# Rebalancing of copies and weight negations between VectorE and ScalarE, and an earlier normalised evacuation of the first key bank

A Trainium2 kernel in Tile, reviewed for correctness before it was run.

## The reference

~~~python
import jax, jax.numpy as jnp
from jax import lax
import numpy as np
D_MODEL = 1024
BATCH = 1
SEQ = 512
DEPTH = 1
CHUNK = 64
QUERY_BLOCK = 128
HEAD_DIM = 64
SB_HEADS = 8
RW_HEADS = 8
BRANCH_WIDTH = 512
N_BRANCHES = 2
DECAY_LORA = 64
ICLR_LORA = 64
GATE_LORA = 160
D_FF = 2816
CONV_WIDTH = 3
NORM_EPS = 1e-6
GN_EPS = 64e-5
SB_COLS = 3 * BRANCH_WIDTH
RW_COLS = 3 * BRANCH_WIDTH + DECAY_LORA + ICLR_LORA + GATE_LORA
GATE_COLS = N_BRANCHES * D_MODEL
IN_COLS = SB_COLS + RW_COLS + GATE_COLS
kernel_name = "stickbreak_rwkv7_gated_hybrid"
def rmsnorm(x, g):
    x32 = x.astype(jnp.float32)
    y = x32 * lax.rsqrt(jnp.mean(x32 * x32, axis=-1, keepdims=True) + NORM_EPS) * g
    return y.astype(x.dtype)
def stick_breaking_attention(q, k, v):
    seq, dh = q.shape[2], q.shape[3]
    scale = dh ** -0.5
    outs = []
    for blk in range(seq // QUERY_BLOCK):
        q0 = blk * QUERY_BLOCK
        q1 = q0 + QUERY_BLOCK
        qb = q[:, :, q0:q1]
        kb = k[:, :, :q1]
        vb = v[:, :, :q1]
        z = jnp.einsum('bhqd,bhkd->bhqk', qb, kb) * scale
        t_pos = q0 + jnp.arange(QUERY_BLOCK)
        s_pos = jnp.arange(q1)
        strict = s_pos[None, :] < t_pos[:, None]
        log_keep = jnp.where(strict, jax.nn.log_sigmoid(-z), 0.0)
        after = lax.cumsum(log_keep, axis=3, reverse=True) - log_keep
        weights = jnp.where(strict, jnp.exp(jax.nn.log_sigmoid(z) + after), 0.0)
        outs.append(jnp.einsum('bhqk,bhkd->bhqd', weights, vb))
    return jnp.concatenate(outs, axis=2)
def token_shift(p, mu):
    prev = jnp.pad(p, ((0, 0), (1, 0), (0, 0)))[:, :-1]
    return p + (prev - p) * mu
def rwkv7_recurrence(r, w, k, v, a, b):
    bsz, _, h, n = r.shape
    def step(state, inp):
        r_t, w_t, k_t, v_t, a_t, b_t = inp
        sa = jnp.einsum('bhvk,bhk->bhv', state, a_t)
        state = (state * w_t[:, :, None, :] + sa[..., None] * b_t[:, :, None, :]
                 + v_t[..., None] * k_t[:, :, None, :])
        y = jnp.einsum('bhvk,bhk->bhv', state, r_t)
        return state, y
    xs = tuple(jnp.moveaxis(t, 1, 0) for t in (r, w, k, v, a, b))
    s0 = jnp.zeros((bsz, h, n, n), jnp.float32)
    _, ys = lax.scan(step, s0, xs)
    return jnp.moveaxis(ys, 0, 1)
def causal_depthwise_conv(u, w, bias):
    c = u.shape[-1]
    y = lax.conv_general_dilated(
        u, w[:, None, :].astype(u.dtype), window_strides=(1,),
        padding=[(CONV_WIDTH - 1, 0)], dimension_numbers=('NWC', 'WIO', 'NWC'),
        feature_group_count=c)
    return y + bias
def hybrid_layer(x, attn_norm_g, w_in, q_norm_g, k_norm_g, rwkv_shift_mu, decay_base, decay_up,
                 iclr_base, iclr_up, out_gate_up, key_k, key_a, bonus_rk, group_norm_w,
                 group_norm_b, branch_gate_b, w_branch, w_out, ffn_norm_g, w_ffn_up,
                 ffn_conv_w, ffn_conv_b, w_ffn_down):
    bsz, seq, _ = x.shape
    f32 = jnp.float32
    heads = lambda t: t.reshape(bsz, seq, -1, HEAD_DIM)
    h = rmsnorm(x, attn_norm_g)
    proj = h @ w_in
    p_sb, p_rw, p_gate = jnp.split(proj, [SB_COLS, SB_COLS + RW_COLS], axis=-1)
    q_sb, k_sb, v_sb = jnp.split(p_sb, 3, axis=-1)
    q_sb = rmsnorm(heads(q_sb), q_norm_g).astype(f32).transpose(0, 2, 1, 3)
    k_sb = rmsnorm(heads(k_sb), k_norm_g).astype(f32).transpose(0, 2, 1, 3)
    v_sb = heads(v_sb).astype(f32).transpose(0, 2, 1, 3)
    o_sb = stick_breaking_attention(q_sb, k_sb, v_sb)
    o_sb = o_sb.transpose(0, 2, 1, 3).reshape(bsz, seq, BRANCH_WIDTH).astype(x.dtype)
    xs = token_shift(p_rw, rwkv_shift_mu).astype(f32)
    c1 = BRANCH_WIDTH
    offs = [c1, 2 * c1, 3 * c1, 3 * c1 + DECAY_LORA, 3 * c1 + DECAY_LORA + ICLR_LORA]
    r, k, v, w_lo, a_lo, g_lo = jnp.split(xs, offs, axis=-1)
    w_log = -jax.nn.softplus(-(decay_base + jnp.tanh(w_lo) @ decay_up)) - 0.5
    decay = jnp.exp(-jnp.exp(w_log))
    iclr = jax.nn.sigmoid(iclr_base + a_lo @ iclr_up)
    gate = jax.nn.sigmoid(g_lo) @ out_gate_up
    kk = heads(k * key_k)
    kk = kk / jnp.maximum(jnp.linalg.norm(kk, axis=-1, keepdims=True), 1e-12)
    k = k * (1.0 + (iclr - 1.0) * key_a)
    rh, wh, kh, vh, ah = heads(r), heads(decay), heads(k), heads(v), heads(iclr)
    y = rwkv7_recurrence(rh, wh, kh, vh, -kk, kk * ah)
    mu = jnp.mean(y, axis=-1, keepdims=True)
    var = jnp.mean(jnp.square(y - mu), axis=-1, keepdims=True)
    y = ((y - mu) * lax.rsqrt(var + GN_EPS)).reshape(bsz, seq, BRANCH_WIDTH)
    y = y * group_norm_w + group_norm_b
    bonus = jnp.sum(rh * kh * bonus_rk, axis=-1, keepdims=True) * vh
    o_rw = ((y + bonus.reshape(bsz, seq, BRANCH_WIDTH)) * gate).astype(x.dtype)
    branches = jnp.stack([o_sb, o_rw], axis=2)
    up = jnp.einsum('bsnc,ncd->bsnd', branches, w_branch)
    gates = jax.nn.sigmoid(p_gate.reshape(bsz, seq, N_BRANCHES, D_MODEL) + branch_gate_b)
    mixed = jnp.sum(gates * up, axis=2)
    x = x + mixed @ w_out
    h2 = rmsnorm(x, ffn_norm_g)
    u = causal_depthwise_conv(h2 @ w_ffn_up, ffn_conv_w, ffn_conv_b)
    u_gate, u_val = jnp.split(u, 2, axis=-1)
    x = x + (jax.nn.silu(u_gate) * u_val) @ w_ffn_down
    return x
def setup_inputs(seed: int = 0) -> dict:
    key = jax.random.key(seed)
    ks = jax.random.split(key, 26)
    L = DEPTH
    def nrm(k, shape, scale):
        return scale * jax.random.normal(k, shape, jnp.float32)
    def gain(k, shape):
        return 1.0 + 0.02 * jax.random.normal(k, shape, jnp.float32)
    return {
        "x": jax.random.normal(ks[0], (BATCH, SEQ, D_MODEL), jnp.float32),
        "attn_norm_g": gain(ks[1], (L, D_MODEL)),
        "w_in": nrm(ks[2], (L, D_MODEL, IN_COLS), D_MODEL ** -0.5),
        "q_norm_g": gain(ks[3], (L, HEAD_DIM)),
        "k_norm_g": gain(ks[4], (L, HEAD_DIM)),
        "rwkv_shift_mu": jax.random.uniform(ks[5], (L, RW_COLS), jnp.float32),
        "decay_base": jax.random.uniform(ks[6], (L, BRANCH_WIDTH), jnp.float32, minval=-6.0, maxval=1.0),
        "decay_up": nrm(ks[7], (L, DECAY_LORA, BRANCH_WIDTH), 0.5 * DECAY_LORA ** -0.5),
        "iclr_base": jax.random.uniform(ks[8], (L, BRANCH_WIDTH), jnp.float32, minval=-1.0, maxval=1.0),
        "iclr_up": nrm(ks[9], (L, ICLR_LORA, BRANCH_WIDTH), 0.5 * ICLR_LORA ** -0.5),
        "out_gate_up": nrm(ks[10], (L, GATE_LORA, BRANCH_WIDTH), GATE_LORA ** -0.5),
        "key_k": 0.85 + 0.02 * jax.random.normal(ks[11], (L, BRANCH_WIDTH), jnp.float32),
        "key_a": gain(ks[12], (L, BRANCH_WIDTH)),
        "bonus_rk": nrm(ks[13], (L, RW_HEADS, HEAD_DIM), 0.1),
        "group_norm_w": gain(ks[14], (L, BRANCH_WIDTH)),
        "group_norm_b": nrm(ks[15], (L, BRANCH_WIDTH), 0.02),
        "branch_gate_b": nrm(ks[16], (L, N_BRANCHES, D_MODEL), 0.02),
        "w_branch": nrm(ks[17], (L, N_BRANCHES, BRANCH_WIDTH, D_MODEL), BRANCH_WIDTH ** -0.5),
        "w_out": nrm(ks[18], (L, D_MODEL, D_MODEL), D_MODEL ** -0.5),
        "ffn_norm_g": gain(ks[19], (L, D_MODEL)),
        "w_ffn_up": nrm(ks[20], (L, D_MODEL, 2 * D_FF), D_MODEL ** -0.5),
        "ffn_conv_w": nrm(ks[21], (L, CONV_WIDTH, 2 * D_FF), CONV_WIDTH ** -0.5),
        "ffn_conv_b": nrm(ks[22], (L, 2 * D_FF), 0.02),
        "w_ffn_down": nrm(ks[23], (L, D_FF, D_MODEL), D_FF ** -0.5),
    }
def reference(x, attn_norm_g, w_in, q_norm_g, k_norm_g, rwkv_shift_mu, decay_base, decay_up,
              iclr_base, iclr_up, out_gate_up, key_k, key_a, bonus_rk, group_norm_w,
              group_norm_b, branch_gate_b, w_branch, w_out, ffn_norm_g, w_ffn_up,
              ffn_conv_w, ffn_conv_b, w_ffn_down):
    for layer in range(DEPTH):
        x = hybrid_layer(
            x, attn_norm_g[layer], w_in[layer], q_norm_g[layer], k_norm_g[layer],
            rwkv_shift_mu[layer], decay_base[layer], decay_up[layer], iclr_base[layer],
            iclr_up[layer], out_gate_up[layer], key_k[layer], key_a[layer], bonus_rk[layer],
            group_norm_w[layer], group_norm_b[layer], branch_gate_b[layer], w_branch[layer],
            w_out[layer], ffn_norm_g[layer], w_ffn_up[layer], ffn_conv_w[layer],
            ffn_conv_b[layer], w_ffn_down[layer])
    return x
_drawn_inputs = setup_inputs
def setup_inputs(seed=0):
    import zlib
    import numpy as np
    out = dict(_drawn_inputs(seed))
    spreads = {}
    factors = {'attn_norm_g': 3.549,
     'q_norm_g': 200.0,
     'k_norm_g': 200.0,
     'decay_up': 7.688,
     'key_k': 200.0,
     'key_a': 8.0,
     'group_norm_w': 185.15,
     'group_norm_b': 191.933,
     'branch_gate_b': 8.0,
     'ffn_norm_g': 21.847,
     'ffn_conv_b': 22.493}
    for name, (base, spread) in spreads.items():
        noise = np.random.default_rng([zlib.crc32(name.encode()), seed]).standard_normal(out[name].shape)
        drawn = base * np.exp(spread * noise) if base else spread * noise
        out[name] = __import__('jax').numpy.asarray(drawn.astype(out[name].dtype))
    for name, factor in factors.items():
        out[name] = (out[name] * factor).astype(out[name].dtype)
    return out
~~~

## The kernel before

This version passed the check below.

Parts that the change does not touch are left out, as marked.

~~~python
import math
from contextlib import ExitStack
import concourse.bass as bass
import concourse.tile as tile
from concourse import mybir
from concourse._compat import with_exitstack
F32 = mybir.dt.float32
F32R = mybir.dt.float32r
BF16 = mybir.dt.bfloat16
AF = mybir.ActivationFunctionType
ALU = mybir.AluOpType
PSUM = bass.MemoryType.PSUM
DRAM = bass.MemoryType.DRAM
P = 128
D = 1024
T = 512
KT = D // P
BW = 512
DFF = 2816
NFF = DFF // P
SBC = 3 * BW
RWC = 3 * BW + 64 + 64 + 160
GOFF = SBC + RWC
CH = 64
NC = T // CH
GAM = math.exp(-0.5)
NORM_EPS = 1e-6
GN_EPS = 64e-5
NEG = -1.0e30
_SPEC = [("ag", 8), ("fg", 8), ("mu", 15), ("db", 4), ("ib", 4), ("keyk", 4), ("keya", 4), ("rk", 4),
         ("gw", 4), ("gb", 4), ("bg", 16), ("qg", 1), ("kg", 1),
         ("cw0", 44), ("cw1", 44), ("cw2", 44), ("cb", 44)]
VOFF = {}
# ... lines 34 to 37 left out
NVEC = _o
NVEC1 = VOFF["cw0"]
_ORDER = mybir.DependencyInfo(mybir.DependencyClass.NoSync, mybir.DependencyReason.DATA)
SET_LE = "natural_log_exp_and_others"
SET_SG = "sigmoid_and_others"
SET_SI = "silu_and_others"
@with_exitstack
def hybrid_block(ctx: ExitStack, tc: tile.TileContext, xT, w_in, vecs, decay_up, iclr_up, out_gate_up,
                 w_branch, w_out, w_up, w_down, out):
    nc = tc.nc
    V, A, G, PE = nc.vector, nc.scalar, nc.gpsimd, nc.tensor
    state = {"load": None, "members": [], "funcs": ()}
    def load_set(name, funcs):
        ld = A.preload_act_table_set(name)
        for m in state["members"]:
            tc.add_manual_dep(ld.ins, m.name, _ORDER, reason="table set order")
        state["load"], state["members"], state["funcs"] = ld, [], funcs
    def act(o, i, func, **kw):
        ins = A.activation(o, i, func, **kw)
        if func in (AF.Exp, AF.Ln, AF.Sigmoid, AF.Tanh, AF.Silu):
            assert func in state["funcs"], func
            tc.add_manual_dep(ins.ins, state["load"].ins.name, _ORDER, reason="table set order")
            state["members"].append(ins.ins)
        return ins
    load_set(SET_LE, (AF.Exp, AF.Ln))
    def f(ap):
        return ap.bitcast(F32)
    cpool = ctx.enter_context(tc.tile_pool(name="const", bufs=1))
    keep = ctx.enter_context(tc.tile_pool(name="keep", bufs=1))
    wpool = ctx.enter_context(tc.tile_pool(name="w", bufs=2))
    dram = ctx.enter_context(tc.tile_pool(name="dram", bufs=2, space=DRAM))
    gdram = ctx.enter_context(tc.tile_pool(name="gdram", bufs=1, space=DRAM))
    psd = ctx.enter_context(tc.tile_pool(name="psd", bufs=2, space=PSUM))
    vec = cpool.tile([P, NVEC1], F32, name="vec")
    none_ = cpool.tile([P, P], F32R, name="none")
    eps_n = cpool.tile([P, 1], F32, name="eps_n")
    V.memset(eps_n, NORM_EPS)
    def vcol(n, i=0, w=1):
        o = VOFF[n] + i
        return vec[:, o : o + w] if o < NVEC1 else state["vec2"][:, o - NVEC1 : o - NVEC1 + w]
    def after(ins, other):
        tc.add_manual_dep(ins.ins, other.ins.name, _ORDER, reason="order")
    def load_w(src, nk):
        raw = wpool.tile([P, KT, P], F32, tag="wraw", name="wraw")
        nc.sync.dma_start(raw[:, 0:nk], src.rearrange("(k p) c -> p k c", p=P))
        hi = wpool.tile([P, KT, P], F32R, tag="whi", name="whi")
        after(A.copy(hi[:, 0:nk], raw[:, 0:nk]), state["last"])
        w = (hi, [], raw)
        for _ in range(1 if nk <= 4 else 2):
            load_w2(w, nk)
        return w
    def load_w2(w, nk=KT):
        hi, los, raw = w
        k0 = 4 * len(los)
        n = min(4, nk - k0)
        lo = wpool.tile([P, 4, P], F32R, tag="wlo", name="wlo", bufs=4)
        if state.get("dma"):
            state["neg"] = state.get("neg", 0) + 1
            if state["neg"] <= 18 or k0:
                V.tensor_scalar(lo[:, 0:n], f(hi[:, k0 : k0 + n]), -1.0, None, op0=ALU.mult)
            else:
                A.mul(lo[:, 0:n], f(hi[:, k0 : k0 + n]), -1.0)
            G.dma_start(lo[:, 0:n], raw[:, k0 : k0 + n], accum_op=ALU.add)
        else:
            V.tensor_tensor(lo[:, 0:n], raw[:, k0 : k0 + n], f(hi[:, k0 : k0 + n]), op=ALU.subtract)
        los.append(lo)
    def split(hi, lo, src):
        A.copy(hi, src)
        V.tensor_tensor(lo, src, f(hi), op=ALU.subtract)
    def mm1(ps, w, k, act, first, last):
        (ah, al), hi, lo = act, w[0][:, k], w[1][k // 4][:, k % 4]
        PE.matmul(ps, hi, ah, start=first, stop=False)
        PE.matmul(ps, hi, al, start=False, stop=False)
        PE.matmul(ps, lo, ah, start=False, stop=last)
    def mm3(ps, w, acts, first=True, last=True):
        for k, act_ in enumerate(acts):
            mm1(ps, w, k, act_, first and k == 0, last and k == len(acts) - 1)
    def bank(pool=None, tag="pd"):
        return (pool or psd).tile([P, T], F32, tag=tag, name=tag)
    hhi = keep.tile([P, KT, T], F32R, tag="hhi", name="hhi")
    hlo = keep.tile([P, KT, T], F32R, tag="hlo", name="hlo")
    h_acts = [(hhi[:, k], hlo[:, k]) for k in range(KT)]
    def f32r_pair(pool, tag):
        if tag == "wt":
            return tuple(pool.tile([P, T], F32R, tag=tag, name=tag + x, bufs=2) for x in "hl")
        return tuple(pool.tile([P, T], F32R, tag=tag + x, name=tag + x) for x in "hl")
    def blk2(ps, mat, hi, lo):
        PE.matmul(ps, mat, hi, start=True, stop=False)
        PE.matmul(ps, mat, lo, start=False, stop=True)
# ... lines 127 to 136 left out
    lup = [cpool.tile([P, BW], F32R, name=f"lup{j}") for j in range(2)]
    wl2 = [cpool.tile([P, T], F32R, name=f"wl2_{j}") for j in range(2)]
    ogu = f32r_pair(cpool, "ogu")
    gl0 = f32r_pair(cpool, "gl0")
    gl1 = cpool.tile([96, T], F32R, name="gl1")
    ogu1 = cpool.tile([96, BW], F32R, name="ogu1")
    TT = cpool.tile([P, NC, CH], F32, name="TT")
    XA = cpool.tile([P, NC, CH], F32, name="XA")
    wl1 = [cpool.tile([P, T], F32R, name=f"wl1_{j}") for j in range(2)]
    klo = [cpool.tile([P, T], F32R, name=f"klo{h}") for h in range(2)]
# ... lines 147 to 149 left out
    U1 = cpool.tile([P, NC, CH // 2], F32, name="U1")
# ... lines 151 to 153 left out
    psr = ph1.enter_context(tc.tile_pool(name="psr", bufs=3, space=PSUM))
    psz = ph1.enter_context(tc.tile_pool(name="psz", bufs=2, space=PSUM))
    pso = ph1.enter_context(tc.tile_pool(name="pso", bufs=1, space=PSUM))
    with tc.tile_pool(name="p0", bufs=1) as p0, \
            tc.manual_schedule(engines={mybir.EngineType.PE, mybir.EngineType.SP}):
        xt = p0.tile([P, KT, T], F32, name="xt")
        xv = xT.rearrange("(k p) t -> p k t", p=P)
        def wtiles():
            raw = wpool.tile([P, KT, P], F32, tag="wraw", name="wraw")
            return wpool.tile([P, KT, P], F32R, tag="whi", name="whi"), [], raw
        def wdma(w, c0, k0, k1):
            nc.sync.dma_start(w[2][:, k0:k1], w_in[k0 * P : k1 * P, c0 : c0 + P].rearrange("(k p) c -> p k c", p=P))
        w0, w1 = wtiles(), wtiles()
        w2 = tuple(p0.tile([P, KT, P], d, name=f"w2{x}") for x, d in (("h", F32R), ("l", F32R), ("r", F32)))
# ... lines 168 to 178 left out
        lraw = [p0.tile([P, BW], F32, name=f"lraw{j}") for j in range(2)]
# ... lines 180 to 182 left out
        tmpc = p0.tile([P, P], F32, name="tmpc")
        V.memset(tmpc, -1.0)
        V.tensor_copy(none_, tmpc)
        pl0, pn, pk0, pr0 = bank(psr, "pr"), bank(psr, "pr"), bank(), bank()
        rs = bank(psz, "pz")
        sq = {}
        def first(w, ps, k, part):
            PE.matmul(ps, w[0][:, k], h_acts[k][part], start=(k + part == 0), stop=False)
        def second(w, ps, k):
            lo = w[1][k // 4][:, k % 4] if isinstance(w[1], list) else w[1][:, k]
            PE.matmul(ps, lo, hhi[:, k], start=False, stop=(k == KT - 1))
        LAG = 3
        for k in range(KT):
            if k % 4 == 0:
                A.copy(w0[0][:, k : k + 4], w0[2][:, k : k + 4])
            act(hhi[:, k], xt[:, k], AF.Identity, scale=vcol("ag", k))
            V.scalar_tensor_tensor(hlo[:, k], xt[:, k], vcol("ag", k), f(hhi[:, k]), op0=ALU.mult, op1=ALU.subtract)
            for part in range(2):
                first(w0, pl0, k, part)
            sq[k] = p0.tile([P, T], F32, name=f"sq{k}")
# ... lines 203 to 205 left out
            if k % 4 == 3:
                A.copy(w1[0][:, k - 3 : k + 1], w1[2][:, k - 3 : k + 1])
            if k >= LAG:
                for part in range(2):
                    first(w1, pk0, k - LAG, part)
            if k % 4 == 3:
                PE.matmul(pn, f(none_), sq[k & 4], start=(k == 3), stop=(k == 7))
        for w in (w0, w1):
            load_w2(w)
            load_w2(w)
        for k in range(KT - LAG, KT):
            for part in range(2):
                first(w1, pk0, k, part)
        for k in range(KT):
            second(w0, pl0, k)
            second(w1, pk0, k)
        def first_parts(w, other):
            for k in (0, 4):
                after(A.copy(w[0][:, k : k + 4], w[2][:, k : k + 4]), other)
        def second_parts(w, other):
            for k in (0, 4):
                after(A.mul(w[1][:, k : k + 4], f(w[0][:, k : k + 4]), -1.0), other)
                G.dma_start(w[1][:, k : k + 4], w[2][:, k : k + 4], accum_op=ALU.add)
        mu1 = cpool.tile([P, 15], F32, name="mu1")
        V.tensor_scalar(mu1, vcol("mu", 0, 15), -1.0, 1.0, op0=ALU.mult, op1=ALU.add)
        wal = p0.tile([P, T], F32, name="wal")
        first_parts(w2, sql)
        second_parts(w2, sql)
        act(rs, pn, AF.Ln, scale=-1.0 / D, bias=eps_n)
        act(rs, rs, AF.Exp, scale=-0.5)
        rss = keep.tile([P, T], F32, tag="rs", name="rss")
        A.copy(rss, rs)
        for k in range(KT):
            xn = p0.tile([P, T], F32, tag="xn", name="xn", bufs=3)
            V.scalar_tensor_tensor(xn, xt[:, k], vcol("ag", k), rs, op0=ALU.mult, op1=ALU.mult)
            state["last"] = A.copy(hhi[:, k], xn)
            (V if k % 2 else G).tensor_tensor(hlo[:, k], xn, f(hhi[:, k]), op=ALU.subtract)
            if k == KT - 1:
                ul = p0.tile([P, T], F32, name="ul")
                V.tensor_tensor(ul, pl0, rss, op=ALU.mult)
                shift_evac(wal, ul, 12)
                load_set(SET_SG, (AF.Sigmoid, AF.Tanh))
                after(state["load"], state["last"])
                act(wal[0:64], wal[0:64], AF.Tanh)
                load_set(SET_LE, (AF.Exp, AF.Ln))
            for part in range(2):
                first(w2, pr0, k, part)
            if k >= LAG:
                second(w2, pr0, k - LAG)
        for k in range(KT - LAG, KT):
            second(w2, pr0, k)
        state["dma"] = True
        ndb = cpool.tile([P, 8], F32, name="ndb")
        V.tensor_scalar(ndb, vcol("db", 0, 8), -1.0, None, op0=ALU.mult)
        ka1 = cpool.tile([P, 4], F32, name="ka1")
        V.tensor_scalar(ka1, vcol("keya", 0, 4), -1.0, 1.0, op0=ALU.mult, op1=ALU.add)
        qg8 = cpool.tile([P, 1], F32, name="qg8")
        V.tensor_scalar(qg8, vcol("qg"), 0.125, None, op0=ALU.mult)
        wfirst = load_w(w_in[:, RW0 + 2 * BW : RW0 + 2 * BW + P], KT)
        for j in range(2):
            hr = slice(64 * j, 64 * j + 64)
            A.copy(wl2[j][hr], wal[hr])
            V.tensor_tensor(wl1[j][hr], wal[hr], f(wl2[j][hr]), op=ALU.subtract)
            G.tensor_copy(wl2[j][64 - 64 * j : 128 - 64 * j], wal[hr])
        for j in range(2):
            hr, ho = slice(64 * j, 64 * j + 64), slice(64 - 64 * j, 128 - 64 * j)
            lt = p0.tile([P, BW], F32R, tag="lt", name="lt", bufs=2)
            G.tensor_copy(lt[ho], lraw[j][ho])
            V.tensor_tensor(lup[j][ho], lraw[j][ho], f(lt[ho]), op=ALU.subtract)
            after(A.copy(lup[j][hr], lraw[j][hr]), state["last"])
        ident = cpool.tile([P, P], F32, name="ident")
        bor = cpool.tile([P, P], F32R, name="bor")
        maskq = cpool.tile([P, P], F32, name="maskq")
        ntri = cpool.tile([P, P], F32R, name="ntri")
        idb = cpool.tile([P, P], BF16, name="idb")
        mskb = cpool.tile([P, P], BF16, name="mskb")
        one = cpool.tile([P, T], F32, name="one")
        eps_g = cpool.tile([P, 1], F32, name="eps_g")
# ... lines 284 to 287 left out
        bo = p0.tile([P, P], F32, name="bo")
# ... lines 289 to 303 left out
        mz = p0.tile([P, P], F32, name="mz")
        V.memset(mz, 0.0)
        G.affine_select(out=mz, in_=mz, compare_op=ALU.is_gt, fill=NEG, base=0,
                        pattern=[[1, P]], channel_multiplier=-1)
        V.tensor_copy(mskb, mz)
        G.memset(TT, 0.0)
        V.memset(one, 1.0)
        V.memset(one[:, 0:T:CH], 0.0)
    o_sb = [gdram.tile([P, T], F32, name=f"osb{i}") for i in range(4)]
    o_rw = []
    atp = ph1.enter_context(tc.tile_pool(name="at", bufs=1, reuse_waits="tile"))
    rwp = ph1.enter_context(tc.tile_pool(name="rw", bufs=1, reuse_waits="tile"))
    N = rwp.tile([P, 32, 32], F32, name="N")
    U = rwp.tile([P, 8, 32], F32, name="U")
    tm = rwp.tile([P, 80], F32, name="tm")
    og_ = rwp.tile([P, BW], F32, tag="Y", name="og_")
    nc.sync.dma_start(og_, out_gate_up[0:128])
    G.tensor_copy(ogu[0], og_)
    G.tensor_tensor(ogu[1], og_, f(ogu[0]), op=ALU.subtract)
    og_ = rwp.tile([P, BW], F32, tag="LV", name="og_")
    for g in range(3):
        nc.sync.dma_start(og_[32 * g : 32 * g + 32], out_gate_up[128:160])
    G.tensor_copy(ogu1, og_[0:96])
    G.tensor_tensor(ogu1[32:64], og_[32:64], f(ogu1[32:64]), op=ALU.subtract)
    def tmp(i):
        return rwp.tile([P, T], F32, tag=f"t{i}", name=f"t{i}")
    def c3(a):
        return a.rearrange("p (c t) -> p c t", t=CH)
    def rbank():
        return bank(psr, "pr")
    HROWS = ((slice(0, 64), slice(64, 128)), (slice(64, 128), slice(0, 64)))
    RD = [dict() for _ in range(4)]
    AD = [dict() for _ in range(4)]
    def evac_rw(p, which, ps, by=None):
        if by is not None:
            u = rwp.tile([P, T], F32, tag="u", name="u")
            V.tensor_tensor(u, ps, by, op=ALU.mult)
            ps = u
        RD[p][which] = rwp.tile([P, T], F32, tag="x" + which, name="x" + which)
        shift_evac(RD[p][which], ps, 4 * "rkv".index(which) + p)
    def evac_at(p, which, ps):
        if which == "v":
            t_ = atp.tile([P, T], F32, tag="e", name="vT", bufs=3)
        else:
            t_ = atp.tile([P, T], F32, tag="raw" + which, name="raw" + which)
        (V.tensor_copy if p == 0 else A.copy)(t_, ps)
        AD[p][which] = t_
    def evac_gl(g, ps):
        u = rwp.tile([P, T], F32, tag="u", name="u")
        n = 32 if g is gl1 else P
        g_ = u[0:n]
        if n < P:
            A.copy(g_, ps[n : 2 * n])
            V.tensor_tensor(g_, g_, ps[0:n], op=ALU.add)
        y = atp.tile([P, T], F32, tag="gs", name="gy")[0:n]
        shift_evac(y, ps if n == P else g_, 13 if n == P else 14, slice(0, n))
        act(g_, y, AF.Abs)
        act(g_, g_, AF.Exp, scale=-1.0)
        act(g_, g_, AF.Ln, bias=1.0)
        V.scalar_tensor_tensor(y, y, 0.0, g_, op0=ALU.min, op1=ALU.subtract)
        if n == P:
            his, lo = gl0[0:1], gl0[1]
        else:
            his, lo = (gl1[0:32], gl1[32:64]), gl1[64:96]
        for hi in his:
            act(hi, y, AF.Exp)
        act(g_, y, AF.Exp)
        V.tensor_tensor(lo, g_, f(his[0]), op=ALU.subtract)
    def rw_stream(p):
        d = RD[p]
        yield ("after", f"prep{p - 1}")
        if p == 0:
            yield ("lat", LAT["rw0"][p])
        sic = []
        for j, bn in ((0, "db"), (1, "ib")):
            pl = rbank()
            first = PE.matmul(pl, lup[j][:, p * P : (p + 1) * P], wl2[j], start=True, stop=False)
            if p + j == 0:
                after(first, state["dense"])
            PE.matmul(pl, lup[j][:, p * P : (p + 1) * P], wl1[j], start=False, stop=True)
            e = tmp(2 + j)
# ... lines 385 to 389 left out
            sic.append(e)
            yield (427, LAT["lup"][p] if j or p else 0)
        s, ic = sic
        c = tmp(0)
# ... lines 394 to 396 left out
        GC = rwp.tile([P, NC, 1], F32, tag="GC", name="GC", bufs=3)
# ... lines 398 to 401 left out
        yield ("lock", "sl")
        sh, sl = f32r_pair(rwp, "sl")
        act(sh, k, AF.Square, scale=vcol("keyk", p))
        act(kk, k, AF.Square, scale=vcol("keyk", p))
# ... lines 406 to 409 left out
        yield ("unlock", "sl")
        V.tensor_scalar(kk, pn, 1.0e-24, None, op0=ALU.max)
        act(kk, kk, AF.Ln)
        act(kk, kk, AF.Exp, scale=-0.5)
# ... lines 414 to 420 left out
        ARV = rwp.tile([P, NC, 3, CH], F32, tag="ARV", name="ARV", bufs=2)
        for h, (hr, _) in enumerate(HROWS):
            A.copy(ARV[hr, :, 2 - h, :], c3(d["v"])[hr])
        BK = rwp.tile([P, NC, 2, CH], F32, tag="BK", name="BK", bufs=1)
        Rp = ARV[:, :, 0, :]
# ... lines 426 to 442 left out
        yield ("lock", "sl")
        rh, rl = f32r_pair(rwp, "sl")
        split(rh, rl, k)
        yield ("lat", LAT["prep"][p])
# ... lines 447 to 449 left out
        rkb = keep.tile([P, T], F32, tag=f"orw{p % 2}", name="rkb")
# ... lines 451 to 453 left out
        sc = dram.tile([2, 2, 8, 32, 32], F32, tag="sc", name="sc")
        QAs = []
        for hf in range(2):
            QA = rwp.tile([P, 4, 2, 256], F32, tag="QA", name="QA", bufs=4)
            QAs.append(QA)
            for c2 in range(2):
# ... lines 460 to 471 left out
                for h in range(2):
                    V.tensor_tensor(QA[:, 2 * c2 : 2 * c2 + 2, h, 64:192],
                                    pp[h][:, 0:256].rearrange("p (j n) -> p j n", j=2),
                                    maskq[:, None, :].broadcast_to([P, 2, P]), op=ALU.mult)
                for h in range(2):
                    A.copy(QA[:, 2 * c2 : 2 * c2 + 2, h].rearrange("p j (s n) -> p j s n", s=4)[:, :, 0:4:3],
                           pp[h][:, 256:512].rearrange("p (j s n) -> p j s n", j=2, s=2))
                yield (1400, LAT["st1"][p])
            for h, (hr, ho) in enumerate(HROWS):
# ... lines 481 to 485 left out
                vs = rwp.tile([P, 4, 1], F32, tag="vs", name="vs", bufs=2)[ho]
                V.tensor_reduce(vs, vv, axis=mybir.AxisListType.X, op=ALU.add)
                G.tensor_scalar(vs, vs, 1.0 / CH, None, op0=ALU.mult)
                G.tensor_tensor(vv, vv, vs.broadcast_to([64, 4, CH]), op=ALU.subtract)
        for g in range(4):
# ... lines 491 to 502 left out
        su = dram.tile([2, 16, 32, 32], F32, tag="su", name="su")
        st = dram.tile([16, 32, 4, 8], F32, tag="st", name="st")
# ... lines 505 to 527 left out
        for ch in range(NC):
            for h, (hr, ho) in enumerate(HROWS):
                QA = QAs[ch // 4]
# ... lines 531 to 534 left out
        LV = rwp.tile([P, NC, CH], F32, tag="LV", name="LV")
        A.copy(LV, c3(pl))
        yield (530, LAT["pl"][p])
        pu = rbank()
# ... lines 539 to 557 left out
        Y = rwp.tile([P, T], F32, tag="Y", name="Y")
        Z = None
        for ch in range(NC):
# ... lines 561 to 570 left out
            V.tensor_copy(QA[0:64, ci, 0, 192:256], pu[0:64, 0:CH])
            A.copy(QA[64:128, ci, 1, 192:256], pu[64:128, 0:CH])
            yield (340 if ch == 0 else 430, LAT["hop"][p])
            if ch < NC - 1:
                pS = rbank()
# ... lines 576 to 578 left out
                Zn = rwp.tile([P, CH], F32, tag="S", name="Z", bufs=2)
                if ch == 0:
                    V.tensor_copy(Zn, pS[:, 0:64])
                else:
                    V.scalar_tensor_tensor(Zn, Z, GC[:, ch], pS[:, 0:64], op0=ALU.mult, op1=ALU.add)
                Z = Zn
            if ch == 0:
                py = rbank()
            for h in range(2):
                PE.matmul(py[64 * h : 64 * h + 64, 0:64], QA[:, ci, h, 192:256], QA[:, ci, h, 64:128],
                          start=(ch == 0), stop=True, skip_group_check=True)
            A.copy(Y[:, ch * CH : (ch + 1) * CH], py[:, 0:64])
            yield (460, LAT["state"][p])
        yield ("set", f"back{p}")
        rv = rwp.tile([P, T], F32, tag="LV", name="rv")
        yield ("lock", "sl")
        sh, sl = f32r_pair(rwp, "sl")
        act(sh, Y, AF.Square)
        act(rv, Y, AF.Square)
# ... lines 598 to 615 left out
        if p < 2:
            o_rw[p] = gdram.tile([P, T], F32, name=f"orw{p}")
            A.dma_start(o_rw[p], rkb)
        yield (860, 0)
    def att_stream(p):
        a = AD[p]
        for which, g in (("q", qg8), ("k", vcol("kg"))):
            yield ("after", f"a{which}{p}")
            raw = a[which]
            sq = atp.tile([P, T], F32, tag="e", name="sq", bufs=3)
            sh, sl = f32r_pair(atp, "wt")
# ... lines 627 to 636 left out
            for h in range(2):
                hr, ho = slice(64 * h, 64 * h + 64), slice(64 - 64 * h, 128 - 64 * h)
                t_ = atp.tile([P, T], F32R, tag=f"{which}{h}", name=f"{which}{h}")
                A.copy(t_[hr], raw[hr])
                if which == "q":
                    V.tensor_tensor(t_[ho], raw[hr], f(t_[hr]), op=ALU.subtract)
                else:
                    A.copy(t_[ho], raw[hr])
                    V.tensor_tensor(klo[h][hr], raw[hr], f(t_[hr]), op=ALU.subtract)
                st2.append(t_)
            a[which + "2"] = st2
            yield (427, LAT["qk"][p])
        yield ("after", f"av{p}")
# ... lines 650 to 653 left out
        vt = [atp.tile([P, 4, P], F32R, tag=t_, name="vt") for t_ in ("rawk", "rawq")]
        pt3 = pt.rearrange("p (b n) -> p b n", b=4)
        for h, (hr, ho) in enumerate(HROWS):
            A.copy(vt[h][:, :, hr], pt3[:, :, hr])
            V.tensor_tensor(vt[h][:, :, ho], pt3[:, :, hr], f(vt[h][:, :, hr]), op=ALU.subtract)
        yield (430, LAT["vt"][p])
# ... lines 660 to 662 left out
        def scores(h, j):
# ... lines 664 to 668 left out
            e = atp.tile([P, T], F32, tag="e", name="e", bufs=3)
# ... lines 670 to 673 left out
            sp = [atp.tile([P, n if j % 2 else T], F32R, tag=f"sp{x}{j if j % 2 else 0}", name=f"sp{x}{j}")[:, 0:n]
# ... lines 675 to 678 left out
            elif j > 0:
                G.tensor_tensor(e[:, P:n], e[:, P:n], st[h, j + 1]["e"][:, 0 : n - P], op=ALU.add)
                ac = [atp.tile([P, 3 * P], F32R, tag=f"ac{x}", name=f"ac{x}")[:, 0:n] for x in "hl"]
                G.tensor_copy(ac[0], e[:, 0:n])
                G.tensor_tensor(ac[1], e[:, 0:n], f(ac[0]), op=ALU.subtract)
            else:
                ac = None
            st[h, j] = dict(z=z, sp=sp, ac=ac, e=e)
            return n * 0.84 + 60
        def weights(h, j):
# ... lines 689 to 698 left out
            w = atp.tile([P, T], F32, tag="e", name="w", bufs=3)
# ... lines 700 to 705 left out
        def values(h, j):
# ... lines 707 to 713 left out
            if j == 0:
                if h == 0:
                    st["ot"] = atp.tile([P, T], F32, tag="q0", name="ot")
                ot = st["ot"]
                A.copy(ot[hr], po[ho])
                V.tensor_tensor(ot[hr], ot[hr], po[hr], op=ALU.add)
            return 2 * n * 0.42
        def lat(j):
            return LAT["att0"][p] + LAT["att1"][p] * (4 - j)
        ready, free = {}, 0.0
        for i in range(-1, len(jobs)):
            if i + 1 < len(jobs):
                yield ("lat", max(0.0, free - clock["now"]))
                cost = scores(*jobs[i + 1])
                ready[i + 1] = clock["now"] + cost + lat(jobs[i + 1][1])
                yield (cost, 0)
            if i >= 0:
                yield ("lat", max(0.0, ready[i] - clock["now"]))
                cost = weights(*jobs[i])
                if i > 0:
                    cost += values(*jobs[i - 1])
                free = clock["now"] + cost + LAT["w"][p]
                yield (cost, 0)
        yield ("lat", LAT["val"][p])
        cost = values(*jobs[-1])
        A.dma_start(o_sb[p], st["ot"])
        yield ("set", f"core{p}")
        yield (cost, 0)
    clock = {"now": 0.0, "events": {f"{n}-1": 0.0 for n in ("prep", "core", "back")}}
    clock["events"]["back-2"] = 0.0
    gates = {}
    def evac_gate(c, b, ps):
        g = atp.tile([P, T], F32, tag="gs", name="gs", bufs=1)
        V.tensor_copy(g, ps)
        gd = gdram.tile([P, T], F32, name=f"gd{c}_{b}")
        A.dma_start(gd, g)
        gates[c, b] = gd
    def load_gl(c0):
        raw = wpool.tile([P, KT, P], F32, tag="wraw", name="wraw")
        nc.sync.dma_start(raw[:, :, 0:32], w_in[:, c0 : c0 + 32].rearrange("(k p) c -> p k c", p=P))
        hi = wpool.tile([P, KT, P], F32R, tag="whi", name="whi")
        A.copy(hi[:, :, 0:32], raw[:, :, 0:32])
        G.tensor_tensor(hi[:, :, 32:64], raw[:, :, 0:32], f(hi[:, :, 0:32]), op=ALU.subtract)
        return hi, None, raw
    def dense_stream():
        rwq, atq = [], []
        for p in range(4):
            for i, w in (1, "k"), (0, "r"), (2, "v"):
                if p > 0 or w == "v":
                    rwq.append((RW0 + i * BW + p * P, evac_rw, (p, w), w + str(p), (f"prep{p - 1}",)))
            for i, w in enumerate("qkv"):
                atq.append((i * BW + p * P, evac_at, (p, w), f"a{w}{p}", (f"core{p - 1}",)))
        gq = [(GOFF + b * D + c * P, evac_gate, (c, b), f"g{c}{b}", ()) for c in range(KT) for b in range(2)]
        for j, g in enumerate((gl0, gl1)):
            gq.insert(int(LAT[f"gl{j}"]), (LR0 + P * (1 + j), evac_gl, (g,), f"gl{j}", ()))
        ev, now = clock["events"], clock
        def pick():
            for q in (rwq, atq):
                if q and all(ev.get(e, 1e12) <= clock["now"] + LAT["ahead"] for e in q[0][4]):
                    return q.pop(0)
            if gq and (rwq or atq or 16 - len(gq) < NGATE):
                return gq.pop(0)
            for q in (rwq, atq):
                if q:
                    return q.pop(0)
        evac_rw(0, "k", pk0, by=rss)
        evac_rw(0, "r", pr0)
        for w in "kr":
            yield ("set", w + "0", LAT["k0"])
        yield ("set", "bank-1", LAT["evac"])
        i, cur = 0, pick()
        assert cur[0] == RW0 + 2 * BW
        nxt = wfirst
        while cur:
            c0, evac, args, name, gate_ev = cur
            for e in gate_ev:
                yield ("after", e)
            yield ("after", f"bank{i - 2}")
            w, cur = nxt, pick()
            if cur:
                nxt = load_gl(cur[0]) if cur[3] == "gl1" else load_w(w_in[:, cur[0] : cur[0] + P], KT)
            ps = bank()
            if name == "gl1":
                for k in range(KT):
                    PE.matmul(ps[0:64], w[0][:, k, 0:64], hhi[:, k], start=(k == 0), stop=False, skip_group_check=True)
                    PE.matmul(ps[0:32], w[0][:, k, 0:32], hlo[:, k], start=False, stop=(k == KT - 1),
                              skip_group_check=True)
                    yield (435, 0)
            else:
                todo = [(w[0][:, k], a) for k in range(KT) for a in h_acts[k]]
                todo += [(w[1][k // 4][:, k % 4], h_acts[k][0]) for k in range(KT)]
                for n, (w_, a) in enumerate(todo):
                    state["dense"] = PE.matmul(ps, w_, a, start=(n == 0), stop=(n == len(todo) - 1))
                    if n % 3 == 2:
                        yield (665, 0)
            evac(*args, ps)
# ... lines 810 to 812 left out
    NGATE = 13
    FULL, SHORT = 0.65, 450
    LAT = dict(evac=5520, ahead=11059, k0=12000, gl0=1, gl1=2, att0=(1332, 762, 1125, 1575),
# ... lines 816 to 818 left out
               solve=(46500, 49755, 50000, 50000), sq=(2447, 1872, 3786, 557), sq_a=(1958, 1741, 1565, 328),
               st1=(717, 868, 792, 329), state=(645, 294, 596, 250), u1=(924, 1406, 2870, 2870),
               val=(959, 312, 2839, 264), vt=(1605, 1360, 1452, 2145), w=(780, 1501, 1265, 1026),
               x=(998, 814, 570, 793))
    def interleave(streams):
        now, events = 0.0, clock["events"]
        events["bank-2"] = 0.0
        events.pop("bank-1", None)
        events["lock", "sl"] = 0.0
        live = [[g, 0.0, None] for g in streams]
        short = 0.0
        while live:
            clock["now"] = now
            pick = None
            for s_ in live:
                if s_[2] is not None and s_[2] in events:
                    s_[1], s_[2] = max(s_[1], events.pop(s_[2]) if s_[2][0] == "lock" else events[s_[2]]), None
            ready = [s_ for s_ in live if s_[2] is None and s_[1] <= now]
            dn = [s_ for s_ in ready if s_[0].__name__ == "dense_stream"]
            oth = sorted([s_ for s_ in ready if s_[0].__name__ != "dense_stream"], key=lambda s_: s_[1])
            if dn and (short > SHORT or not oth):
                pick = dn[0]
            elif oth:
                pick = oth[0]
            if pick is None:
                t_ = min(s_[1] for s_ in live if s_[2] is None)
                now = t_
                continue
            try:
# ... lines 848 to 859 left out
            elif y[0] == "set":
                events[y[1]] = now + (y[2] if len(y) > 2 else 0.0)
            else:
                now += y[0]
                pick[1] = now + y[1]
# ... lines 865 to 870 left out
    ph1.close()
    state["dma"] = False
    load_set(SET_SG, (AF.Sigmoid, AF.Tanh))
    late = ctx.enter_context(tc.tile_pool(name="late", bufs=1, reuse_waits="tile"))
    state["vec2"] = late.tile([P, NVEC - NVEC1], F32, name="vec2")
    A.dma_start(state["vec2"], vecs[:, NVEC1:])
    ph2 = ExitStack()
    psf = ctx.enter_context(tc.tile_pool(name="psf", bufs=5, space=PSUM, reuse_waits="tile"))
    p2 = ph2.enter_context(tc.tile_pool(name="p2", bufs=1, reuse_waits="tile"))
    oh = p2.tile([P, 8, T], F32R, name="oh")
    ol = p2.tile([P, 8, T], F32R, name="ol")
    for i, t_ in enumerate(o_sb + o_rw):
        if i < 6:
            os_ = p2.tile([P, T], F32, tag="os", name="os", bufs=6)
            nc.sync.dma_start(os_, t_)
            t_ = os_
        split(oh[:, i], ol[:, i], t_)
    mh = p2.tile([P, KT, T], F32R, name="mh")
    ml = p2.tile([P, KT, T], F32R, name="ml")
    for c in sorted(range(KT), key=lambda c: (c, 0) in gates):
        terms = []
        for b in range(2):
            g = p2.tile([P, T], F32, tag="g", name="g", bufs=5)
            if (c, b) in gates:
                nc.sync.dma_start(g, gates[c, b])
                act(g, g, AF.Sigmoid, bias=vcol("bg", b * KT + c))
            else:
                w = load_w(w_in[:, GOFF + b * D + c * P : GOFF + b * D + (c + 1) * P], KT)
                pg = bank(psf, "pf")
# ... lines 900 to 911 left out
    x2 = [late.tile([P, T], F32, name=f"x2_{i}") for i in range(5)]
    x2 += [keep.tile([P, T], F32, tag=t_, name="x2_" + t_) for t_ in ("rs", "orw0", "orw1")]
    h2h = keep.tile([P, KT, T], F32R, tag="hhi", name="h2h")
    h2l = keep.tile([P, KT, T], F32R, tag="hlo", name="h2l")
    for c in range(KT):
        xr = p2.tile([P, T], F32, tag="xr", name="xr", bufs=2)
# ... lines 918 to 922 left out
        xg = p2.tile([P, T], F32, tag="xg", name="xg", bufs=2)
        act(xg, x2[c], AF.Identity, scale=vcol("fg", c))
        split(h2h[:, c], h2l[:, c], xg)
        if c == 0:
            rs2 = late.tile([P, T], F32, name="rs2")
            act(rs2, x2[c], AF.Square)
        else:
            sq = p2.tile([P, T], F32, tag="sq", name="sq", bufs=2)
# ... lines 931 to 934 left out
    p3 = ctx.enter_context(tc.tile_pool(name="p3", bufs=2))
    dh = p3.tile([P, NFF, T], F32R, name="dh", bufs=1)
    dl = p3.tile([P, NFF, T], F32R, name="dl", bufs=1)
    for b in range(NFF):
        cv = []
        for j in range(2):
# ... lines 941 to 950 left out
            u = p3.tile([P, T], F32, tag="u", name="u")
            V.tensor_tensor(u, ps, rs2, op=ALU.mult)
            c_ = p3.tile([P, T], F32, tag=f"cv{j}", name=f"cv{j}")
# ... lines 954 to 962 left out
    for c in range(KT):
        ps = bank(psf, "pf")
        for k0 in range(0, NFF, KT):
            nk = min(KT, NFF - k0)
            w = load_w(w_down[k0 * P : (k0 + nk) * P, c * P : (c + 1) * P], nk)
            mm3(ps, w, [(dh[:, k0 + k], dl[:, k0 + k]) for k in range(nk)], first=(k0 == 0), last=(k0 + nk == NFF))
        V.tensor_tensor(x2[c], ps, x2[c], op=ALU.add)
        nc.sync.dma_start(out[c * P : (c + 1) * P], x2[c])
def _layout(inp):
# ... lines 972 to 979 left out
    cols = {"ag": col(g("attn_norm_g"), 8), "fg": col(g("ffn_norm_g"), 8), "mu": col(mu_p, 15),
# ... lines 981 to 984 left out
            "qg": np.tile(g("q_norm_g"), 2)[:, None], "kg": np.tile(g("k_norm_g"), 2)[:, None]}
# ... lines 986 to 989 left out
def kernel(**inputs):
# ... lines 991 to 995 left out
    for name, a in _layout(inputs).items():
        a = np.ascontiguousarray(a)
        arrays[f"in_{name}"] = a
        args[name] = nc.dram_tensor(f"in_{name}", a.shape, mybir.dt.from_np(a.dtype), kind="ExternalInput").ap()
    args["out"] = nc.dram_tensor("out_T", (D, T), F32, kind="ExternalOutput").ap()
    with tile.TileContext(nc) as tc:
        hybrid_block(tc, **args)
    r = run_bass_kernel_spmd(nc, [arrays], core_ids=[0])
    return np.ascontiguousarray(r.results[0]["out_T"].T)[None]
~~~

## The change

The change takes work off VectorE during the interleaved attention and recurrence phase. PSUM evacuations of the first attention head pair and of the branch gates move to ScalarE, as does every low-part weight negation with k0 = 4 after the first 18. The first key projection is now scaled by the RMS factor during the normalisation loop, into a tile that borrows the idle `orw1` slot of `keep`. Its PSUM bank is therefore free sooner, and the evacuation no longer needs a scratch tile in `rwp`.

~~~diff
--- before.py
+++ after.py
@@ -92,9 +92,9 @@
         n = min(4, nk - k0)
         lo = wpool.tile([P, 4, P], F32R, tag="wlo", name="wlo", bufs=4)
         if state.get("dma"):
             state["neg"] = state.get("neg", 0) + 1
-            if state["neg"] <= 18 or k0:
+            if state["neg"] <= 18:
                 V.tensor_scalar(lo[:, 0:n], f(hi[:, k0 : k0 + n]), -1.0, None, op0=ALU.mult)
             else:
                 A.mul(lo[:, 0:n], f(hi[:, k0 : k0 + n]), -1.0)
             G.dma_start(lo[:, 0:n], raw[:, k0 : k0 + n], accum_op=ALU.add)
@@ -239,8 +239,11 @@
             xn = p0.tile([P, T], F32, tag="xn", name="xn", bufs=3)
             V.scalar_tensor_tensor(xn, xt[:, k], vcol("ag", k), rs, op0=ALU.mult, op1=ALU.mult)
             state["last"] = A.copy(hhi[:, k], xn)
             (V if k % 2 else G).tensor_tensor(hlo[:, k], xn, f(hhi[:, k]), op=ALU.subtract)
+            if k == 3:
+                uk = keep.tile([P, T], F32, tag="orw1", name="uk")
+                V.tensor_tensor(uk, pk0, rss, op=ALU.mult)
             if k == KT - 1:
                 ul = p0.tile([P, T], F32, name="ul")
                 V.tensor_tensor(ul, pl0, rss, op=ALU.mult)
                 shift_evac(wal, ul, 12)
@@ -333,21 +336,17 @@
         return bank(psr, "pr")
     HROWS = ((slice(0, 64), slice(64, 128)), (slice(64, 128), slice(0, 64)))
     RD = [dict() for _ in range(4)]
     AD = [dict() for _ in range(4)]
-    def evac_rw(p, which, ps, by=None):
-        if by is not None:
-            u = rwp.tile([P, T], F32, tag="u", name="u")
-            V.tensor_tensor(u, ps, by, op=ALU.mult)
-            ps = u
+    def evac_rw(p, which, ps):
         RD[p][which] = rwp.tile([P, T], F32, tag="x" + which, name="x" + which)
         shift_evac(RD[p][which], ps, 4 * "rkv".index(which) + p)
     def evac_at(p, which, ps):
         if which == "v":
             t_ = atp.tile([P, T], F32, tag="e", name="vT", bufs=3)
         else:
             t_ = atp.tile([P, T], F32, tag="raw" + which, name="raw" + which)
-        (V.tensor_copy if p == 0 else A.copy)(t_, ps)
+        A.copy(t_, ps)
         AD[p][which] = t_
     def evac_gl(g, ps):
         u = rwp.tile([P, T], F32, tag="u", name="u")
         n = 32 if g is gl1 else P
@@ -743,9 +742,9 @@
     clock["events"]["back-2"] = 0.0
     gates = {}
     def evac_gate(c, b, ps):
         g = atp.tile([P, T], F32, tag="gs", name="gs", bufs=1)
-        V.tensor_copy(g, ps)
+        A.copy(g, ps)
         gd = gdram.tile([P, T], F32, name=f"gd{c}_{b}")
         A.dma_start(gd, g)
         gates[c, b] = gd
     def load_gl(c0):
@@ -775,9 +774,9 @@
                 return gq.pop(0)
             for q in (rwq, atq):
                 if q:
                     return q.pop(0)
-        evac_rw(0, "k", pk0, by=rss)
+        evac_rw(0, "k", uk)
         evac_rw(0, "r", pr0)
         for w in "kr":
             yield ("set", w + "0", LAT["k0"])
         yield ("set", "bank-1", LAT["evac"])
~~~

## The check

The check is the build for the chip, then a run in the instruction-level simulator with its race detector on. The run must end, and the outputs must be finite and agree with the reference within bounds. The ways it can end:

A. it passes
B. a data race: two accesses to the same memory (SBUF, PSUM or DRAM) that nothing orders, a PSUM bank conflict among them
C. a semaphore race: a wait that different increments can meet, or an increment or clear that is not ordered with a wait and can change what the wait sees
D. deadlock or hang: instructions wait on each other for ever, whether the build finds the cycle, the simulator stops, or the run times out
E. NaN or inf turns up in an output or on the way
F. wrong values: finite, but they differ from the reference by more than the check allows
G. a read of memory that was never written or still holds another tile's data, or an access out of bounds
H. the build refuses the kernel: no space, an operand or instruction that the hardware rules do not allow, or a check of the builder such as low-precision accumulation
I. the chip stops the program with an error

## The review, before the run

**`uk` in slot `orw1`.** This place is the riskiest, because it gives a single-buffer slot a new first tenant.
- The tenants in code order are `uk`, `rkb` for p=1, `rkb` for p=3 and `x2_orw1`. All are [P, T] F32, so the slot keeps its size.
- `uk` is written once, by `V.tensor_tensor(uk, pk0, rss, op=ALU.mult)`. It is read only by the `shift_evac` inside `evac_rw(0, "k", uk)`, the first evacuation in `dense_stream`.
- `rkb` for p=1 is emitted after stream 1 passes `("after", "prep0")`. Stream 0's preparation needs `xk`, which that same `shift_evac` produces. The last read of `uk` therefore precedes the next tenant's first write in code order, so the slot wait is satisfiable and forms no cycle.
- `keep` is not an overlay of `p0`, `atp` or `rwp`, so `uk` survives the closing of `p0`.

**Is `pk0` complete at k == 3 of the second loop?**
- Its 16 `first(w1, pk0, ...)` and 8 `second(w1, pk0, k)` matmuls are all emitted before that loop. The one with `stop=(k == KT - 1)` is among them.
- PE is on a manual schedule, and Tile orders the VectorE read after the last matmul.
- While VectorE reads, PE is writing `pr0`, the other `psd` bank, so the two engines are not on one bank.
- The third `psd` bank comes from `ps = bank()` in `dense_stream`. It reuses the `pk0` slot and waits for that VectorE read, which now comes earlier.

**`rss`.** `A.copy(rss, rs)` is emitted before the loop, so the operand is written. Its last visible reader is now inside `p0`, and the next tenant of tag `rs` is `x2_rs`, far later.

**Value of `uk`.** It is the same product as before, with one PSUM and one SBUF operand. Only the destination tile differs. `shift_evac` already took an SBUF source here and for `ul`.

**Python scope and signatures.** `uk` is a local of `hybrid_block` that `dense_stream` closes over, and it is assigned before the generator runs. The visible `evac_rw` calls pass `(p, which, ps)`, and the only visible `by=` call was converted.

**Tag `u` in `rwp`.** `evac_gl` still allocates it at [P, T], so the pool size is unchanged. `uk` adds no bytes because `orw1` already existed. The PSUM bank count is unchanged.

**`load_w2` on ScalarE.**
- `hi` already holds float32r values, so multiplying by -1 is exact on either engine.
- The same `A.mul` path already served k0 = 0 for counts above 18.
- `G.dma_start(..., accum_op=ALU.add)` reads and rewrites `lo` after it. Tile tracks that dependency whichever engine wrote `lo`.
- `wlo` still has 4 slots, filled in the same order.

**`evac_at` and `evac_gate` on ScalarE.**
- `A.copy` of F32 from PSUM to F32 is what `evac_at` already did for p > 0.
- Copies and multiplies need no particular activation table. The Trainium skill's ScalarE page on activation LUTs lists copy and identity among the functions present in every set, so the `load_set` ordering is not disturbed.
- `g` has one buffer. The next `A.copy(g, ps)` must wait for `A.dma_start(gd, g)`, which was issued earlier on the same queue, so the wait can be met. The DMA's wait on the ScalarE copy is Tile's to emit.

**Deadlock over slots.** Emission order depends on `clock`, `LAT` and the yields, none of which changed. In code order every tenant's last access precedes the next tenant's first write. The `after` edges and table edges still point forward, so some earliest instruction can always proceed.

**Numerics and NaN.** No new arithmetic is introduced and no unwritten region is read. `uk` is written in full before use.

**Least trusted place.** This is the reuse of `orw1` by `uk` across the `p0` boundary. The bodies of `shift_evac` and the later `rkb` code are not shown, but the ordering argued above does not depend on their details.

Chances: A 93%, B 1.5%, C 0.5%, D 2%, E 0.5%, F 1%, G 0.5%, H 1%, I 0%.

Forecast: A

## The result

The version passed the check. It also gave the right result on a Trainium2 chip.

## An earlier try

An earlier version of this change deadlocked:

~~~text
DeadlockException: Deadlock detected!
Tile pd_486 (needed by I-487, InstMatmult from kernel.py::805) is waiting for a slot of tag 'pd' (without tag= or offset=, a tile's tag is its name) of pool 'psd' (bufs=2); all of that tag's slots are held by pd_144, pd_430.
Tile whi_515 (needed by I-516, InstTensorCopy from kernel.py::84) is waiting for a slot of tag 'whi' (without tag= or offset=, a tile's tag is its name) of pool 'w' (bufs=2); all of that tag's slots are held by whi_422, whi_478.
Tile wraw_651 (needed by I-652, InstDMACopy from kernel.py::82) is waiting for a slot of tag 'wraw' (without tag= or offset=, a tile's tag is its name) of pool 'w' (bufs=2); all of that tag's slots are held by wraw_513, wraw_567.
If the tiles on a line above must be live at the same time, raise bufs= for their tag or give some of them another tag.
  line 1000, in kernel: with tile.TileContext(nc) as tc:
~~~

From that version to this one:

~~~diff
--- before.py
+++ after.py
@@ -235,19 +235,19 @@
         act(rs, rs, AF.Exp, scale=-0.5)
         rss = keep.tile([P, T], F32, tag="rs", name="rss")
         A.copy(rss, rs)
         for k in range(KT):
             xn = p0.tile([P, T], F32, tag="xn", name="xn", bufs=3)
             V.scalar_tensor_tensor(xn, xt[:, k], vcol("ag", k), rs, op0=ALU.mult, op1=ALU.mult)
             state["last"] = A.copy(hhi[:, k], xn)
             (V if k % 2 else G).tensor_tensor(hlo[:, k], xn, f(hhi[:, k]), op=ALU.subtract)
             if k == 3:
-                uk = p0.tile([P, T], F32, name="uk")
+                uk = keep.tile([P, T], F32, tag="orw1", name="uk")
                 V.tensor_tensor(uk, pk0, rss, op=ALU.mult)
             if k == KT - 1:
                 ul = p0.tile([P, T], F32, name="ul")
                 V.tensor_tensor(ul, pl0, rss, op=ALU.mult)
                 shift_evac(wal, ul, 12)
                 load_set(SET_SG, (AF.Sigmoid, AF.Tanh))
                 after(state["load"], state["last"])
                 act(wal[0:64], wal[0:64], AF.Tanh)
                 load_set(SET_LE, (AF.Exp, AF.Ln))
~~~

## Which parts matter

Each of these was run through the same check:

- the change without its part at lines 96 to 96 (from `if state["neg"] <= 18 or k0:`) of the kernel before: passed the check
- the change without its part at lines 337 to 341 (from `def evac_rw(p, which, ps, by=None):`) of the kernel before: passed the check

## Why

**The pool that holds `uk` decides.** The earlier try differs from this version in one line: `uk = p0.tile([P, T], F32, name="uk")` became `uk = keep.tile([P, T], F32, tag="orw1", name="uk")`. The first form deadlocked in the build and the second passes. The rest of the change was the same in both, so it did not cause the deadlock by itself.

In code order, `uk` is written inside the `p0` block, at `k == 3`. The block then closes, `atp` and `rwp` open, and `N`, `U`, `tm` and `og_` are taken from `rwp`. Only later does `evac_rw(0, "k", uk)` run, as the first evacuation of `dense_stream`. Its `shift_evac` reads `uk` and writes `RD[p][which]`, an `rwp` tile.

With `uk` in `p0`, its release therefore stood behind an instruction that itself needs room in a pool opened after `p0`. If that tile, or an `rwp` or `atp` tile that the instruction depends on, lies on `uk`'s bytes, the holder comes first in code order and its release waits for its own successor.

The message fits this but does not name `uk` or `p0`. It lists `pd_486` waiting behind `pd_144` and `pd_430`. The code takes the `psd` tiles in the order `pk0`, `pr0`, then one per trip of `dense_stream`, and a tile of one tag is first written in that order, so both holders come before the waiter. A stalled evacuation keeps such a bank, and the `whi` and `wraw` loads behind it then run out of slots. Which `rwp` or `atp` tile closed the cycle is not shown.

In `keep`, `uk` outlives `p0`. The next tenant of `orw1` is `rkb` of p=1. That stream begins with `yield ("after", f"prep{p - 1}")`, and preparation of p=0 uses the key tile made from `uk`. The last read of `uk` thus precedes the next first write. A single-buffer tag whose next tenant was written by an instruction that this read depends on would have stalled in the same way (not run).

**`pk0` is complete when it is read.** Its 16 `first` and 8 `second` matmuls, the last with `stop=(k == KT - 1)`, all precede the normalisation loop that takes `uk`. Tile orders the VectorE read after them. Taking `uk` before the `second` matmuls would have read the bank in the middle of its accumulation group, before the low weight parts are added (not run). PE fills `pr0` meanwhile, which is the other `psd` bank.

**Weight negation.** Each `load_w` issued after `state["dma"] = True` and before it is cleared makes two `load_w2` calls, so the first 18 calls are nine weight blocks, `wfirst` among them. After them both halves use `A.mul(..., -1.0)`, where before only k0 = 0 did. The factor is exact, and Tile orders the accumulating DMA after either engine's write. The run with `if state["neg"] <= 18 or k0:` restored also passed, so correctness does not rest on this part.

**Signature of `evac_rw`.** Putting `by=None` back passed as well. With the call `evac_rw(0, "k", uk)` the branch is dead, so this run says nothing about `uk`.

**Copies moved to ScalarE.** `A.copy(t_, ps)` was already the path for p > 0, and `g` is still filled before `A.dma_start(gd, g)`. No run isolates these two moves. The passing check covers them only together with the rest.

## On a chip

This version also gave the right result on a Trainium2 chip, so what is still open on correctness lies outside the check and that run. Whether moving the copies and negations to ScalarE makes the kernel faster is not settled, because no timing is shown.

## The review in hindsight

The forecast was right. The deciding step was the line "`keep` is not an overlay of `p0`, `atp` or `rwp`, so `uk` survives the closing of `p0`", together with the ordering of `orw1`'s tenants through `prep0`. The earlier try confirms that this was the place to look: with `uk` in `p0` and nothing else different, the build deadlocked. The review also named the reuse of `orw1` across the `p0` boundary as the least trusted place.

One weakness is real. The paragraph "Deadlock over slots" states that "In code order every tenant's last access precedes the next tenant's first write" for the whole kernel, although it was worked out only for `orw1` and a few other slots. The question that this placement turns on is narrower. A tile written in `p0` and read by an instruction that writes into a pool opened after `p0` closes may hold the bytes which that instruction, or one it depends on, needs. The review had the facts for this but did not spell out the cycle that the other placement could make.

## What to carry to other kernels

When a result is computed earlier than before, check that its tile's pool outlives the last reader, and not only that the value is the same. A tile from a pool that closes, read by an instruction that writes into a pool opened later, can make a release wait on its own successor; here moving that one tile to a longer-lived pool turned a build deadlock into a pass. When borrowing an idle single-buffer tag, list its tenants in code order and find the line that puts the last read before the next first write.
